# A change to a kernel

A Trainium2 kernel in Tile. Each change is traced through the code before it is run; then its result is given, and at the end why.

## The inputs

From the reference program:

~~~python
D_MODEL = 1024
BATCH = 1
SEQ = 1024
DEPTH = 1
ATT_HEADS = 8
HEAD_DIM = 64
D_ATT = ATT_HEADS * HEAD_DIM
Q_BLOCK = 128
ATT_SCALE = HEAD_DIM ** -0.5
FORGET_BIAS_MEAN = 2.0
D_CONV = 256
CONV_WIDTH = 31
POOL_WINDOWS = (2, 4, 8, 16)
N_POOL = len(POOL_WINDOWS)
POOL_GROUP = 64
D_POOL = N_POOL * POOL_GROUP
D_MIX = D_ATT + D_CONV + D_POOL
D_IN = 3 * D_ATT + ATT_HEADS + 2 * D_CONV + D_POOL
D_FF = 2816
FFN_CONV_WIDTH = 3
EPS = 1e-6
NEG = -1e30
kernel_name = 'hybrid_fox_conformer_pool_block'
_drawn_inputs = setup_inputs
def setup_inputs(seed: int = 0) -> dict:
    key = jax.random.key(seed)
    ks = jax.random.split(key, 20)
    f32 = jnp.float32
    L = DEPTH
    def nrm(k, shape, scale):
        return jax.random.normal(k, shape, f32) * scale
    return {
        'x': nrm(ks[0], (BATCH, SEQ, D_MODEL), 1.0),
        'norm1_g': 1.0 + nrm(ks[1], (L, D_MODEL), 0.02),
        'w_in': nrm(ks[2], (L, D_MODEL, D_IN), D_MODEL ** -0.5),
        'b_f': FORGET_BIAS_MEAN + nrm(ks[3], (L, ATT_HEADS), 0.5),
        'q_norm_g': 1.0 + nrm(ks[4], (L, HEAD_DIM), 0.02),
        'k_norm_g': 1.0 + nrm(ks[5], (L, HEAD_DIM), 0.02),
        'conv_dw_w': nrm(ks[6], (L, CONV_WIDTH, D_CONV), CONV_WIDTH ** -0.5),
        'conv_dw_b': nrm(ks[7], (L, D_CONV), 0.02),
        'conv_ln_g': 1.0 + nrm(ks[8], (L, D_CONV), 0.02),
        'conv_ln_b': nrm(ks[9], (L, D_CONV), 0.02),
        'conv_pw_w': nrm(ks[10], (L, D_CONV, D_CONV), D_CONV ** -0.5),
        'pool_w': nrm(ks[11], (L, N_POOL, POOL_GROUP, POOL_GROUP), POOL_GROUP ** -0.5),
        'pool_scale': 1.0 + nrm(ks[12], (L, D_POOL), 0.1),
        'w_out': nrm(ks[13], (L, D_MIX, D_MODEL), D_MIX ** -0.5),
        'norm2_g': 1.0 + nrm(ks[14], (L, D_MODEL), 0.02),
        'w_up': nrm(ks[15], (L, D_MODEL, 2 * D_FF), D_MODEL ** -0.5),
        'ffn_dw_w': nrm(ks[16], (L, FFN_CONV_WIDTH, 2 * D_FF), FFN_CONV_WIDTH ** -0.5),
        'w_down': nrm(ks[17], (L, D_FF, D_MODEL), D_FF ** -0.5),
    }
def setup_inputs(seed=0):
    import zlib
    import numpy as np
    out = dict(_drawn_inputs(seed))
    spreads = {}
    factors = {'norm1_g': 3.933,
     'q_norm_g': 8.0,
     'k_norm_g': 8.0,
     'conv_dw_b': 4.931,
     'conv_ln_g': 26.554,
     'conv_ln_b': 24.68,
     'norm2_g': 4.339}
    for name, (base, spread) in spreads.items():
        noise = np.random.default_rng([zlib.crc32(name.encode()), seed]).standard_normal(out[name].shape)
        drawn = base * np.exp(spread * noise) if base else spread * noise
        out[name] = __import__('jax').numpy.asarray(drawn.astype(out[name].dtype))
    for name, factor in factors.items():
        out[name] = (out[name] * factor).astype(out[name].dtype)
    return out
~~~

## The kernel

This version passes the check below.

~~~python
from contextlib import ExitStack
import concourse.bass as bass
import concourse.tile as tile
from concourse import mybir
from concourse.masks import make_identity
from concourse._compat import with_exitstack
F32 = mybir.dt.float32
F32R = mybir.dt.float32r
BF16 = mybir.dt.bfloat16
AF = mybir.ActivationFunctionType
ALU = mybir.AluOpType
AX = mybir.AxisListType
PSUM = bass.MemoryType.PSUM
P = 128
S = 1024
D = 1024
NT = S // P
KT = D // P
H = 8
DH = 64
D_IN = 2312
C_V, C_A, C_B, C_P = 1024, 1544, 1800, 2056
D_FF = 2816
NF = D_FF // P
CW = 31
PAD = CW - 1
EPS = 1e-6
BIG = 1e30
PC_G1, PC_CB, PC_LG, PC_LB, PC_PS = 0, 8, 10, 12, 14
PC_QG, PC_KG, PC_DW, PC_FW, PC_BF = 16, 17, 18, 80, 212
PC_N = 220
@with_exitstack
def tile_hybrid_block(ctx: ExitStack, tc: tile.TileContext, x: bass.AP, xT: bass.AP, prm: bass.AP,
                      g2: bass.AP, w_in: bass.AP, conv_pw: bass.AP, pool_w: bass.AP, w_out: bass.AP,
                      w_up: bass.AP, w_down: bass.AP, out: bass.AP):
    nc = tc.nc
    left = dict(side="left")
    right = dict(side="right")
    def split(dst_hi, dst_lo, src, lo=None):
        nc.scalar.copy(out=dst_hi, in_=src)
        (lo or nc.vector).tensor_tensor(out=dst_lo, in0=src, in1=dst_hi.bitcast(F32), op=ALU.subtract)
    def mm3(ps, a_hi, a_lo, b_hi, b_lo, first, last, more=False):
        nc.tensor.matmul(ps, a_hi, b_hi, start=first, stop=False, skip_group_check=more)
        nc.tensor.matmul(ps, a_hi, b_lo, start=False, stop=False, skip_group_check=more)
        nc.tensor.matmul(ps, a_lo, b_hi, start=False, stop=last, skip_group_check=more)
    const = ctx.enter_context(tc.tile_pool(name="const", bufs=1, **left))
    mxa = ctx.enter_context(tc.tile_pool(name="mxa", bufs=2, **left))
    s8 = ctx.enter_context(tc.tile_pool(name="s8", bufs=6, **right))
    par = const.tile([P, PC_N], F32, name="par")
    nc.sync.dma_start(out=par, in_=prm)
    def pc(col):
        return par[:, col:col + 1]
    ident = const.tile([P, P], F32, name="ident")
    make_identity(nc, ident)
    sel = const.tile([64, H], F32R, name="sel")
    nc.vector.tensor_tensor(out=sel, in0=ident[0:64, 0:8], in1=ident[0:64, 32:40], op=ALU.add)
    ident_b = const.tile([P, P], BF16, name="ident_b")
    nc.vector.tensor_copy(out=ident_b, in_=ident)
    mask_b = const.tile([P, P], BF16, name="mask_b")
    nc.gpsimd.memset(mask_b, 0.0)
    nc.gpsimd.affine_select(out=mask_b, in_=mask_b, pattern=[[-1, P]], compare_op=ALU.is_ge, fill=BIG, base=0,
                            channel_multiplier=1)
    nhalf = const.tile([P, H], F32, name="nhalf")
    nc.vector.memset(nhalf, -0.5)
    nqg = const.tile([P, 1], F32, name="nqg")
    nc.vector.tensor_scalar(out=nqg, in0=pc(PC_QG), scalar1=-(DH ** -0.5), scalar2=None, op0=ALU.mult)
    def rsqrt(dst, ss, n, cols):
        nc.gpsimd.tensor_scalar(out=dst, in0=ss, scalar1=1.0 / n, scalar2=EPS, op0=ALU.mult, op1=ALU.add)
        nc.gpsimd.tensor_tensor(out=dst, in0=dst, in1=nhalf[:, 0:cols], op=ALU.pow)
    cum_ctx = ExitStack()
    cumx = cum_ctx.enter_context(tc.tile_pool(name="cump", bufs=1, **right)).tile([64, S], F32R, name="cumx")
    rstd = const.tile([P, NT], F32, name="rstd")
    pa = ExitStack()
    hp = pa.enter_context(tc.tile_pool(name="hp", bufs=1, **left))
    wp = pa.enter_context(tc.tile_pool(name="wp", bufs=16, **left))
    tp_ = pa.enter_context(tc.tile_pool(name="tp_", bufs=3, **left))
    pa2 = ExitStack()
    rp = pa2.enter_context(tc.tile_pool(name="rp", bufs=5, **right))
    sp = pa2.enter_context(tc.tile_pool(name="sp", bufs=2, **right))
    psS_ctx = ExitStack()
    psS = psS_ctx.enter_context(tc.tile_pool(name="psS", bufs=2, space=PSUM))
    pmm = pa.enter_context(tc.tile_pool(name="pmm", bufs=4, space=PSUM))
    ptp = pa.enter_context(tc.tile_pool(name="ptp", bufs=2, space=PSUM))
    def raw(shape, name):
        t = rp.tile([P, 1056], F32, name=name, tag="raw")
        return t[0:shape[0], 0:shape[1]]
    def mmps():
        return pmm.tile([P, 512], F32, name="mm", tag="mm")
    def tpps():
        return ptp.tile([P, 512], F32, name="tp", tag="tp")
    hT = [[hp.tile([P, S], F32R, name=f"h{p}_{k}") for k in range(KT)] for p in "hl"]
    hhi, hlo = hT
    def load_xT(k):
        xr = raw((P, S), "xr")
        if k > 0:
            nc.sync.dma_start(out=xr, in_=xT[k * P:(k + 1) * P, :])
        for half in range(2):
            sl = slice(half * 512, half * 512 + 512)
            if k == 0:
                nc.sync.dma_start(out=xr[:, sl], in_=xT[0:P, sl])
            nc.scalar.activation(out=hhi[k][:, sl], in_=xr[:, sl], func=AF.Copy, scale=pc(PC_G1 + k))
            nc.vector.scalar_tensor_tensor(out=hlo[k][:, sl], in0=xr[:, sl], scalar=pc(PC_G1 + k),
                                           in1=hhi[k][:, sl].bitcast(F32), op0=ALU.mult, op1=ALU.subtract)
    wt = {}
    def load_w(k, c0, widths, lo=None):
        n = sum(widths)
        wr = raw((P, n), "wr")
        nc.sync.dma_start(out=wr, in_=w_in[k * P:(k + 1) * P, c0:c0 + n])
        o = 0
        for w in widths:
            t = wp.tile([P, 2, 264], F32R, name="w", tag="w")
            split(t[:, 0, 0:w], t[:, 1, 0:w], wr[:, o:o + w], lo)
            wt[(c0 + o, k)] = t
            o += w
    mcp = [mxa.tile([P, 4, 512], F32, name=f"mcp{g}", tag="mx") for g in range(2)]
    u = s8.tile([P, 2, 1056], F32, name="u", tag="s8")
    acc = s8.tile([P, 2, 1056], F32, name="acc", tag="s8")
    vv = [s8.tile([P, 2112], F32, name=f"v{i}", tag="s8")[:, 0:2048].rearrange("p (t c) -> p t c", t=NT)
          for i in range(2)]
    rb = s8.tile([P, 2112], F32, name="rb", tag="s8")[:, 0:S]
    put = s8.tile([P, 2, 1056], F32, name="pu", tag="s8")
    xst = [v.rearrange("p t c -> p (t c)")[:, a * D:(a + 1) * D] for v in vv for a in range(2)]
    pd = sp.tile([P, 2, 16], F32, name="pd", bufs=1)
    pw_hl = sp.tile([P, 2, 2, P], F32R, name="pw_hl", bufs=1)
    cw_hl = sp.tile([P, 2, 2, 256], F32R, name="cw_hl", bufs=1)
    fgt = sp.tile([P, NT, H], F32, name="fgt", bufs=1)
    nc.vector.memset(u[:, :, 0:PAD], 0.0)
    feats = [("b", 0), ("a", 0), ("b", 1), ("a", 1), ("p", 0), ("p", 1)]
    c_of = {"a": C_A, "b": C_B, "p": C_P}
    def feat_mm(ps, f, k, half):
        kind, i = f
        t = wt[(c_of[kind], k)]
        sl = slice(half * 512, half * 512 + 512)
        ws = slice(i * P, (i + 1) * P)
        mm3(ps, t[:, 0, ws], t[:, 1, ws], hhi[k][:, sl], hlo[k][:, sl], k == 0, k == KT - 1)
    def feat_evac(pss, f, half):
        kind, i = f
        sl = slice(half * 512, half * 512 + 512)
        if kind == "b":
            ub = u[:, i, PAD + half * 512:PAD + half * 512 + 512]
            nc.vector.tensor_tensor(out=ub, in0=pss, in1=rb[:, sl], op=ALU.mult)
            nc.scalar.activation(out=ub, in_=ub, func=AF.Sigmoid)
        if kind == "a":
            ua = u[:, i, PAD + half * 512:PAD + half * 512 + 512]
            ar = raw((P, 512), "ar")
            nc.vector.tensor_tensor(out=ar, in0=pss, in1=rb[:, sl], op=ALU.mult)
            nc.gpsimd.tensor_tensor(out=ua, in0=ar, in1=ua, op=ALU.mult)
        else:
            nc.vector.tensor_tensor(out=pu[i][:, 16 + half * 512:528 + half * 512], in0=pss, in1=rb[:, sl],
                                    op=ALU.mult)
    def x_stats(t):
        xt = xst[t % 4]
        nc.sync.dma_start(out=xt, in_=x[t * P:(t + 1) * P, :])
        nc.scalar.activation(out=xt, in_=xt, func=AF.Square, accum_out=ssq[:, t:t + 1])
    ones = sp.tile([P, P], F32, name="ones", bufs=1)
    nc.vector.memset(ones, 1.0)
    ssq = sp.tile([P, NT], F32, name="ssq", bufs=1)
    pu = []
    def row_bcast(half):
        ts = slice(half * 4, half * 4 + 4)
        rsqrt(rstd[:, ts], ssq[:, ts], D, 4)
        dg = acc[:, half, 0:512]
        for j in range(4):
            nc.vector.tensor_scalar(out=dg[:, j * P:(j + 1) * P], in0=ident,
                                    scalar1=rstd[:, half * 4 + j:half * 4 + j + 1], scalar2=None, op0=ALU.mult)
        ps = tpps()
        nc.tensor.matmul(ps, ones, dg, start=True, stop=True)
        nc.vector.tensor_copy(out=rb[:, half * 512:half * 512 + 512], in_=ps)
    def pool_work():
        pos = sp.tile([P, 16], F32, name="pos", bufs=1)
        nc.gpsimd.iota(pos, pattern=[[1, 16]], base=1, channel_multiplier=0,
                       allow_small_or_imprecise_dtypes=True)
        invw = sp.tile([P, 2], F32, name="invw", bufs=1)
        for g, w in enumerate((2, 4, 8, 16)):
            rows = slice((g % 2) * 64, (g % 2) * 64 + 64)
            nc.vector.tensor_scalar(out=pd[rows, g // 2, :], in0=pos[rows], scalar1=float(w), scalar2=None,
                                    op0=ALU.min)
            nc.vector.memset(invw[rows, g // 2:g // 2 + 1], 1.0 / w)
        nc.vector.reciprocal(out=pd, in_=pd)
        for i in range(2):
            cur = pu[i]
            for s in range(2 if i == 0 else 4):
                sh = 1 << s
                last = s == (1 if i == 0 else 3)
                nxt = raw((P, 1056), "pn")
                nc.vector.memset(nxt[:, 0:16], 0.0)
                rows = slice(64, P) if last else slice(0, P)
                nc.vector.tensor_tensor(out=nxt[rows, 16:16 + S], in0=cur[rows, 16:16 + S],
                                        in1=cur[rows, 16 - sh:16 - sh + S], op=ALU.add)
                if last:
                    nc.vector.tensor_copy(out=nxt[0:64, 16:16 + S], in_=cur[0:64, 16:16 + S])
                cur = nxt
                yield
            ui = pu[i][:, 16:16 + S]
            m16 = sp.tile([P, 16], F32, name="m16")
            nc.vector.tensor_tensor(out=m16, in0=cur[:, 16:32], in1=pd[:, i, :], op=ALU.mult)
            nc.vector.tensor_tensor(out=m16, in0=m16, in1=ui[:, 0:16], op=ALU.subtract)
            d = raw((P, S), "d")
            nc.vector.scalar_tensor_tensor(out=d, in0=cur[:, 16:16 + S], scalar=invw[:, i:i + 1], in1=ui,
                                           op0=ALU.mult, op1=ALU.subtract)
            nc.vector.tensor_copy(out=d[:, 0:16], in_=m16)
            yield
            for half in range(2):
                dhl = sp.tile([P, 2, 512], F32R, name="dhl", tag="shl")
                split(dhl[:, 0], dhl[:, 1], d[:, half * 512:half * 512 + 512])
                ps = tpps()
                mm3(ps, pw_hl[:, 0, i, :], pw_hl[:, 1, i, :], dhl[:, 0], dhl[:, 1], True, True)
                nc.vector.tensor_scalar(out=mcp[half][:, 2 + i, :], in0=ps, scalar1=pc(PC_PS + i), scalar2=None,
                                        op0=ALU.mult)
                yield
    def taps(c):
        for half in range(2):
            o = half * 512
            a = acc[:, c, o:o + 512]
            nc.vector.tensor_scalar(out=a, in0=u[:, c, o:o + 512], scalar1=pc(PC_DW + c * CW),
                                    scalar2=pc(PC_CB + c), op0=ALU.mult, op1=ALU.add)
            yield
            for j in range(1, CW):
                nc.vector.scalar_tensor_tensor(out=a, in0=u[:, c, o + j:o + j + 512],
                                               scalar=pc(PC_DW + c * CW + j), in1=a, op0=ALU.mult, op1=ALU.add)
                yield
    def conv_tail(half):
        o = half * 512
        yt = raw((P, S), "y").rearrange("p (t c) -> p t c", t=4)
        for t in range(4):
            ps = tpps()
            for c in range(2):
                nc.tensor.transpose(out=ps[:, c * P:(c + 1) * P], in_=acc[:, c, o + t * P:o + (t + 1) * P],
                                    identity=ident)
            st = sp.tile([P, 6], F32, name="st")
            nc.vector.bn_stats(out=st, in_=ps[:, 0:256])
            mv = sp.tile([P, 2], F32, name="mv")
            nc.vector.bn_aggr(out=mv, in_=st)
            rs = sp.tile([P, 1], F32, name="rs")
            rsqrt(rs, mv[:, 1:2], 1.0, 1)
            nc.vector.tensor_scalar(out=yt[:, t, :], in0=ps[:, 0:256], scalar1=mv[:, 0:1], scalar2=rs, op0=ALU.subtract,
                                    op1=ALU.mult)
            yield
        shl = []
        for c in range(2):
            ps = tpps()
            for t in range(4):
                nc.tensor.transpose(out=ps[:, t * P:(t + 1) * P], in_=yt[:, t, c * P:(c + 1) * P], identity=ident)
            sf = raw((P, 512), "sf")
            nc.scalar.activation(out=sf, in_=ps, func=AF.Silu, scale=pc(PC_LG + c), bias=pc(PC_LB + c))
            s_ = sp.tile([P, 2, 512], F32R, name="s_", tag="shl")
            split(s_[:, 0], s_[:, 1], sf)
            shl.append(s_)
            yield
        for n in range(2):
            ps = tpps()
            for c in range(2):
                mm3(ps, cw_hl[:, 0, c, n * P:(n + 1) * P], cw_hl[:, 1, c, n * P:(n + 1) * P],
                    shl[c][:, 0], shl[c][:, 1], c == 0, c == 1)
            nc.vector.tensor_copy(out=mcp[half][:, n, :], in_=ps)
            yield
    def side_work():
        yield from taps(0)
        yield from taps(1)
        yield from conv_tail(0)
        yield from conv_tail(1)
        yield from pool_work()
    bg = side_work()
    def step(n):
        for _ in range(n):
            next(bg, None)
    early, late = feats[:2], feats[2:]
    fps = {(f, half): mmps() if f[0] == "a" else psS.tile([P, 512], F32, name="s", tag="s")
           for f in early for half in range(2)}
    for k in range(KT):
        load_w(k, C_A, (256, 256))
        load_xT(k)
        for f in early:
            for half in range(2):
                feat_mm(fps[f, half], f, k, half)
    for t in range(NT):
        x_stats(t)
    for k in range(KT):
        load_w(k, C_P, (256,), nc.gpsimd)
    pu += [put[:, i, :] for i in range(2)]
    for i in range(2):
        nc.vector.memset(pu[i][:, 0:16], 0.0)
    for half in range(2):
        row_bcast(half)
    for f in early:
        for half in range(2):
            feat_evac(fps[f, half], f, half)
    for f in late:
        for half in range(2):
            ps = mmps()
            for k in range(KT):
                feat_mm(ps, f, k, half)
            feat_evac(ps, f, half)
            step(7)
    cwr = raw((P, 512), "cwr").rearrange("p (c n) -> p c n", c=2)
    nc.sync.dma_start(out=cwr, in_=conv_pw.rearrange("(c p) n -> p c n", p=P))
    split(cw_hl[:, 0], cw_hl[:, 1], cwr)
    pwr = raw((P, 256), "pwr").rearrange("p (c n) -> p c n", c=2)
    nc.vector.memset(pwr, 0.0)
    for g in range(4):
        ps_ = slice((g % 2) * 64, (g % 2) * 64 + 64)
        nc.sync.dma_start(out=pwr[ps_, g // 2, (g % 2) * 64:(g % 2) * 64 + 64], in_=pool_w[g])
    split(pw_hl[:, 0], pw_hl[:, 1], pwr)
    tok_chunks = [(C_V, 256), (C_V + 256, 264), (0, 256), (512, 256), (256, 256), (768, 256)]
    qk = {}
    def tok_mm(c0, w, t):
        ps = mmps()
        ts = slice(t * P, (t + 1) * P)
        for k in range(KT):
            w_ = wt[(c0, k)]
            mm3(ps[:, 0:w], hhi[k][:, ts], hlo[k][:, ts], w_[:, 0, 0:w], w_[:, 1, 0:w], k == 0, k == KT - 1)
        return ps
    def gate_cumsum():
        fz = sp.tile([P, NT * H], F32, name="fz", bufs=1)
        z = fgt.rearrange("p t h -> p (t h)")
        nc.vector.scalar_tensor_tensor(out=fz, in0=z, scalar=-1.0, in1=z, op0=ALU.mult, op1=ALU.max)
        nc.scalar.activation(out=fz, in_=fz, func=AF.Exp, scale=-1.0)
        nc.vector.tensor_scalar(out=fz, in0=fz, scalar1=1.0, scalar2=None, op0=ALU.add)
        nc.scalar.activation(out=fz, in_=fz, func=AF.Ln)
        nc.vector.scalar_tensor_tensor(out=fz, in0=z, scalar=0.0, in1=fz, op0=ALU.min, op1=ALU.subtract)
        lf = raw((H, S), "lf")
        for half in range(2):
            ps = tpps()
            for j in range(4):
                t = half * 4 + j
                nc.tensor.transpose(out=ps[0:H, j * P:(j + 1) * P], in_=fz[:, t * H:(t + 1) * H], identity=ident)
            nc.vector.tensor_copy(out=lf[:, half * 512:half * 512 + 512], in_=ps[0:H, :])
        cum = raw((H, S), "cum")
        nc.vector.tensor_tensor_scan(out=cum, data0=lf, data1=lf, initial=0.0, op0=ALU.add, op1=ALU.min)
        nc.vector.memset(cumx.bitcast(F32), 0.0)
        nc.vector.tensor_copy(out=cumx[0:H], in_=cum)
        nc.vector.tensor_tensor(out=cumx[32:32 + H], in0=cum, in1=cumx[0:H].bitcast(F32), op=ALU.subtract)
    qkT = {}
    qkp_ctx = ExitStack()
    rows = [slice(0, 64), slice(64, 128)]
    def prep_pair(pr, bank):
        ch, off = pr // 2, (pr % 2) * P
        tl = []
        for e in range(2):
            tl.append([qkp.tile([P, S], F32R, name=n, tag=n) for n in ("qT", "kh", "kl")])
            qkT[2 * pr + e] = tl[e]
        for src in range(2):
            for half in range(2):
                ps = bank()
                sl = slice(half * 512, half * 512 + 512)
                for j in range(4):
                    nc.tensor.transpose(out=ps[:, j * P:(j + 1) * P],
                                        in_=qk[src, ch][:, half * 4 + j, off:off + P], identity=ident)
                for e in range(2):
                    r, o = rows[e], rows[1 - e]
                    qT, kh, kl = tl[e]
                    hi, lo, gain = (qT, qT, nqg[r]) if src == 0 else (kh, kl, par[r, PC_KG:PC_KG + 1])
                    ro = o if src == 0 else r
                    nc.scalar.activation(out=hi[r, sl], in_=ps[r, :], func=AF.Copy, scale=gain)
                    nc.vector.scalar_tensor_tensor(out=lo[ro, sl], in0=ps[r, :], scalar=gain,
                                                   in1=hi[r, sl].bitcast(F32), op0=ALU.mult, op1=ALU.subtract)
                    if src == 1:
                        for t in (kh, kl):
                            nc.sync.dma_start(out=t[o, sl].bitcast(F32), in_=t[r, sl].bitcast(F32))
                yield
    for k in range(KT):
        load_w(k, C_V, (256, 264), nc.gpsimd)
    for ci, (c0, w) in enumerate(tok_chunks):
        if ci >= 2:
            dst = s8.tile([P, 2112], F32, name="qk", tag="s8")[:, 0:2048].rearrange("p (t c) -> p t c", t=NT)
            qk[ci % 2, (ci - 2) // 2] = dst
        if ci == 4:
            for _ in bg:
                pass
            pa2.close()
            qkp = qkp_ctx.enter_context(tc.tile_pool(name="qkp", bufs=3, **right))
            bg = prep_pair(0, tpps)
        for t in range(NT):
            ps = tok_mm(c0, w, t)
            if ci + 2 < len(tok_chunks):
                load_w(t, tok_chunks[ci + 2][0], (256,), nc.gpsimd)
            if ci < 2:
                nc.scalar.activation(out=vv[ci][:, t, :], in_=ps[:, 0:256], func=AF.Copy, scale=rstd[:, t:t + 1])
                if ci == 1:
                    nc.vector.scalar_tensor_tensor(out=fgt[:, t, :], in0=ps[:, 256:264],
                                                   scalar=rstd[:, t:t + 1],
                                                   in1=par[:, PC_BF:PC_BF + H], op0=ALU.mult, op1=ALU.add)
                step(3)
            else:
                sq = tp_.tile([P, DH], F32, name="sq")
                ss = tp_.tile([P, 4], F32, name="ss")
                for e in range(4):
                    nc.scalar.activation(out=sq, in_=ps[:, e * DH:(e + 1) * DH], func=AF.Square,
                                         scale=rstd[:, t:t + 1], accum_out=ss[:, e:e + 1])
                rsqrt(ss, ss, DH, 4)
                nc.gpsimd.tensor_scalar(out=ss, in0=ss, scalar1=rstd[:, t:t + 1], scalar2=None, op0=ALU.mult)
                nc.vector.tensor_tensor(out=dst[:, t, :].rearrange("p (h d) -> p h d", d=DH),
                                        in0=ps[:, 0:256].rearrange("p (h d) -> p h d", d=DH),
                                        in1=ss[:, :, None].broadcast_to([P, 4, DH]), op=ALU.mult)
                step(3 if ci < 4 else 1)
        if ci == 1:
            gate_cumsum()
    for _ in bg:
        pass
    pa.close()
    mxb = ctx.enter_context(tc.tile_pool(name="mxb", bufs=4, **left))
    matt = [mxb.tile([P, 4, 512], F32, name=f"matt{g}", tag="mx") for g in range(2)]
    pb = ExitStack()
    bp = pb.enter_context(tc.tile_pool(name="bp", bufs=2, **left))
    psT = pb.enter_context(tc.tile_pool(name="psT", bufs=3, space=PSUM))
    psX = pb.enter_context(tc.tile_pool(name="psX", bufs=1, space=PSUM))
    psF = pb.enter_context(tc.tile_pool(name="psF", bufs=2, space=PSUM))
    def xbank():
        return psX.tile([P, 512], F32, name="px", tag="px")
    def fbank():
        return psF.tile([P, 512], F32, name="f", tag="f")
    hd = {}
    def prep_head(h):
        vhl = bp.tile([P, NT, P], F32R, name="vhl")
        src = vv[h // 4][:, :, (h % 4) * DH:(h % 4) * DH + DH]
        split(vhl[:, :, 0:DH], vhl[:, :, DH:P], src, nc.gpsimd)
        ck = bp.tile([P, S], F32, name="ck")
        for half in range(2):
            ps = fbank()
            sl = slice(half * 512, half * 512 + 512)
            nc.tensor.matmul(ps, sel[:, h:h + 1].broadcast_to([64, P]), cumx[:, sl], start=True, stop=True)
            nc.scalar.copy(out=ck[:, sl], in_=ps)
        hd[h] = (vhl, ck)
    pr_t = {}
    def scores(h, g):
        qT, kh, kl = qkT[h]
        vhl, ck = hd[h]
        for i in (2 * g, 2 * g + 1):
            n = (i + 1) * P
            pt = bp.tile([P, 256 * (g + 1)], F32, name=f"p{g}", bufs=2)
            m = bp.tile([P, 2], F32, name="m", bufs=8)
            init = 3e38
            for c0 in range(0, n, 512):
                c1 = min(n, c0 + 512)
                ps = psS.tile([P, 512], F32, name="s", tag="s")
                for b, part in enumerate((kh, kl)):
                    nc.tensor.matmul(ps[:, 0:c1 - c0], qT[:, i * P:(i + 1) * P], part[:, c0:c1], start=b == 0,
                                     stop=b == 1 and c1 < n)
                if c1 == n:
                    nc.tensor.matmul(ps[:, n - P - c0:n - c0], ident_b, mask_b, start=False, stop=True)
                mc = m[:, c0 // 512:c0 // 512 + 1]
                nc.vector.tensor_tensor_reduce(out=pt[:, c0:c1], in0=ps[:, 0:c1 - c0], in1=ck[:, c0:c1], scale=1.0,
                                               scalar=init, op0=ALU.add, op1=ALU.min, accum_out=mc)
                init = mc
            l = bp.tile([P, 2], F32, name="l", bufs=8)
            nc.scalar.activation(out=pt[:, 0:n], in_=pt[:, 0:n], func=AF.Exp, scale=-1.0, bias=init,
                                 accum_out=l[:, 0:1])
            nc.vector.reciprocal(out=l[:, 1:2], in_=l[:, 0:1])
            nc.gpsimd.tensor_tensor(out=pt[:, 0:n], in0=pt[:, 0:n], in1=l[:, 1:2].broadcast_to([P, n]), op=ALU.mult)
            pr_t[h, i] = pt
    def values(h, g):
        vhl, ck = hd[h]
        p0, p1 = pr_t[h, 2 * g], pr_t[h, 2 * g + 1]
        po = xbank()
        for jj in range(g + 1):
            ps = psT.tile([P, 512], F32, name="t", tag="t")
            j0, j1 = 2 * jj, 2 * jj + 1
            srcs = [(p0, j0), (p1, j0), (p1, j1)] if jj == g else [(p0, j0), (p1, j0), (p0, j1), (p1, j1)]
            for a, (p, j) in enumerate(srcs):
                nc.tensor.transpose(out=ps[:, a * P:(a + 1) * P], in_=p[:, j * P:(j + 1) * P], identity=ident)
            n = len(srcs) * P
            pt = bp.tile([P, 2, 512], F32R, name="pt", bufs=4)
            split(pt[:, 0, 0:n], pt[:, 1, 0:n], ps[:, 0:n])
            c = 512 - n if jj == g else 0
            for b in range(2):
                if jj == 0 and b == 1:
                    pt0 = pt
                else:
                    nc.tensor.matmul(po[:, 0:256], vhl[:, j0, :], pt[:, b, 0:256], start=jj + b == 0, stop=False)
                nc.tensor.matmul(po[:, c:256], vhl[:, j1, :], pt[:, b, 256:n], start=False, stop=False)
        nc.tensor.matmul(po[:, 0:256], vhl[:, 0, :], pt0[:, 1, 0:256], start=False, stop=True)
        r = slice((h % 2) * 64, (h % 2) * 64 + 64)
        tmp = bp.tile([P, 256], F32, name="at")
        nc.scalar.copy(out=tmp[r, :], in_=po[64:128, 0:256])
        o = (g % 2) * 256
        nc.vector.tensor_tensor(out=matt[g // 2][r, h // 2, o:o + 256], in0=po[0:64, 0:256], in1=tmp[r, :], op=ALU.add)
    x2 = [None] * 4
    wo = {}
    def load_wo(half, k0, pool, bufs=2):
        sl = slice(half * 512, half * 512 + 512)
        for a in range(2):
            t = s8.tile([P, 2112], F32R, name="wo", tag="s8")[:, 0:2048].rearrange("p (k a n) -> p k a n", k=2, a=2)
            for b in range(2):
                k = k0 + 2 * a + b
                wr = pool.tile([P, 512], F32, name="wor", bufs=bufs)
                nc.sync.dma_start(out=wr, in_=w_out[k * P:(k + 1) * P, sl])
                split(t[:, b, 0], t[:, b, 1], wr, nc.gpsimd)
                wo[k, half] = t[:, b]
    def x2_slice(t, half):
        return x2[t // 2][:, (t % 2) * D + half * 512:(t % 2) * D + half * 512 + 512]
    def mix_mm(ps, m, half, k0):
        for n in range(4):
            w = wo[k0 + n, half]
            mm3(ps, m[:, 0, n, :], m[:, 1, n, :], w[:, 0], w[:, 1], n == 0, n == 3)
    def mix_out(g, half):
        for t in range(4 * g, 4 * g + 4):
            m = bp.tile([P, 2, 4, P], F32R, name="ms", bufs=1)
            o = (t % 4) * P
            split(m[:, 0], m[:, 1], mcp[g][:, :, o:o + P], nc.gpsimd)
            xr = bp.tile([P, 512], F32, name="wor")
            sl = slice(half * 512, half * 512 + 512)
            nc.sync.dma_start(out=xr, in_=x[t * P:(t + 1) * P, sl])
            ps = fbank()
            mix_mm(ps, m, half, 4)
            nc.vector.tensor_tensor(out=x2_slice(t, half), in0=ps, in1=xr, op=ALU.add)
            yield
    def mix_work():
        x2[0] = mxb.tile([P, 2048], F32, name="x2", tag="mx")
        x2[1] = mxb.tile([P, 2048], F32, name="x2", tag="mx")
        load_wo(0, 4, bp)
        yield from mix_out(0, 0)
        while not prep_done[0]:
            yield
        load_wo(1, 4, bp)
        yield from mix_out(0, 1)
        x2[2] = mxa.tile([P, 2048], F32, name="x2", tag="mx")
        x2[3] = s8.tile([P, 2112], F32, name="x2s", tag="s8")[:, 0:2048]
        yield from mix_out(1, 0)
        load_wo(0, 0, bp)
        yield from mix_out(1, 1)
    prep_done = [False]
    fill = mix_work()
    stages = [(h, g) for h in range(H) for g in (3, 0, 2, 1)]
    LOOK = 3
    prep_head(0)
    for st in stages[:LOOK]:
        scores(*st)
    pp = None
    for n, (h, g) in enumerate(stages):
        if n % 4 == 0 and h + 1 < H:
            prep_head(h + 1)
        if n + LOOK < len(stages):
            scores(*stages[n + LOOK])
        if n % 8 == 1 and h + 2 < H:
            pp = prep_pair(h // 2 + 1, fbank)
        if pp is not None:
            next(pp, None)
            prep_done[0] |= h == 5 and n % 8 == 7
        values(h, g)
        if n >= 4 and (n % 2 == 0 or prep_done[0]):
            next(fill, None)
    for _ in fill:
        pass
    pb.close()
    psS_ctx.close()
    qkp_ctx.close()
    cum_ctx.close()
    mlp = ExitStack()
    hp2 = mlp.enter_context(tc.tile_pool(name="hp2", bufs=8, **left))
    wx = mlp.enter_context(tc.tile_pool(name="wx", bufs=1, **left))
    ps_ctx = ExitStack()
    psE = ps_ctx.enter_context(tc.tile_pool(name="psE", bufs=1, space=PSUM))
    pcx = ExitStack()
    cp = pcx.enter_context(tc.tile_pool(name="cp", bufs=2, **left))
    psC = pcx.enter_context(tc.tile_pool(name="psC", bufs=2, space=PSUM))
    psD = pcx.enter_context(tc.tile_pool(name="psD", bufs=2, space=PSUM))
    x2d = tc.dram_tile([NT, P, D], F32, name="x2d")
    gd = tc.dram_tile([NF, P, S], F32, name="gd")
    def slot(pool, tag, name, dtype=F32):
        n = 2112 if tag == "s8" else 2048
        return pool.tile([P, n], dtype, name=name, tag=tag)[:, 0:2048].rearrange("p (q n) -> p q n", q=4)
    def hx(name, dtype=F32):
        return slot(hp2, "hx", name, dtype)
    hq = {q: hx(f"h{q}") for q in ("11", "21")}
    T = {q: (hx(f"t{q}h", F32R), hx(f"t{q}l", F32R)) for q in ("11", "21")}
    hq.update({q: hx(f"h{q}") for q in ("12", "22")})
    g2b = cp.tile([P, D], F32, name="g2b", bufs=1)
    nc.sync.dma_start(out=g2b, in_=g2)
    ms = {}
    def mix_att(t, half):
        g, o = t // 4, (t % 4) * P
        if half == 0:
            ms[t] = cp.tile([P, 2, 4, P], F32R, name="ms", bufs=3)
            split(ms[t][:, 0], ms[t][:, 1], matt[g][:, :, o:o + P])
        ps = psC.tile([P, 512], F32, name="c", tag="c")
        mix_mm(ps, ms[t], half, 0)
        xs = x2_slice(t, half)
        nc.vector.tensor_tensor(out=xs, in0=ps, in1=xs, op=ALU.add)
    raws, hl = {}, {}
    def load_up(f):
        raws[f] = slot(wx, "wx", "wur")
        nc.sync.dma_start(out=raws[f], in_=w_up[f].rearrange("p q k n -> p q (k n)"))
    def split_raw(f):
        hi = slot(mxb, "mx", "wuh", F32R)
        lo = slot(mxb, "mx", "wul", F32R)
        split(hi[:, 0:3], lo[:, 0:3], raws[f][:, 0:3])
        hl[f] = [(hi, lo)]
    SKEW = 2
    load_up(0)
    load_wo(1, 0, cp, 4)
    for t in range(SKEW):
        mix_att(t, 0)
    for t in range(NT):
        mix_att(t, 1)
        if t + SKEW < NT:
            mix_att(t + SKEW, 0)
        xh = cp.tile([P, D], F32, name="xh")
        xs = x2[t // 2][:, (t % 2) * D:(t % 2) * D + D]
        nc.gpsimd.dma_start(out=x2d[t], in_=xs)
        ss = cp.tile([P, 1], F32, name="ss2")
        nc.scalar.activation(out=xh, in_=xs, func=AF.Square, accum_out=ss)
        rsqrt(ss, ss, D, 1)
        nc.vector.scalar_tensor_tensor(out=xh, in0=xs, scalar=ss, in1=g2b, op0=ALU.mult, op1=ALU.mult)
        for q in range(2):
            ps = psD.tile([P, 512], F32, name="d", tag="d")
            for j in range(4):
                nc.tensor.transpose(out=ps[:, j * P:(j + 1) * P], in_=xh[:, (q * 4 + j) * P:(q * 4 + j + 1) * P],
                                    identity=ident)
            ts = slice((t % 4) * P, (t % 4) * P + P)
            pq = ps.rearrange("p (k n) -> p k n", k=4)
            quad = f"{q + 1}{t // 4 + 1}"
            if quad in T:
                hi, lo = T[quad]
                split(hi[:, :, ts], lo[:, :, ts], pq)
            nc.scalar.copy(out=hq[quad][:, :, ts], in_=pq)
        if t == 3:
            split_raw(0)
    pcx.close()
    ep = mlp.enter_context(tc.tile_pool(name="ep", bufs=4, **left))
    psO = ps_ctx.enter_context(tc.tile_pool(name="psO", bufs=1, space=PSUM))
    def ex(name, dtype=F32):
        return slot(ep, "ep", name, dtype)
    def sub(out, a, b):
        nc.vector.tensor_tensor(out=out, in0=a, in1=b, op=ALU.subtract)
    ws = {}
    def add_sums(f):
        r = raws[f]
        s = ws[f] = ex("ws")
        nc.vector.tensor_tensor(out=s[:, 0], in0=r[:, 3], in1=r[:, 2], op=ALU.add)
        sub(s[:, 1], s[:, 0], r[:, 0])
        sub(s[:, 2], r[:, 0], r[:, 3])
        sub(s[:, 3], r[:, 1], s[:, 1])
    def split_sums(f):
        hi, lo = ex("wsh", F32R), ex("wsl", F32R)
        split(hi, lo, ws[f])
        hl[f].append((hi, lo))
    def prod(ps, side, i, q, first, last):
        (hi, lo), (th, tl) = side, T[q]
        for k in range(4):
            ks = slice(k * P, k * P + P)
            mm3(ps, hi[:, i, ks], lo[:, i, ks], th[:, k], tl[:, k], first and k == 0, last and k == 3, True)
    def taps3(ac, us, e, f):
        w0 = PC_FW + (e * NF + f) * 3
        nc.scalar.activation(out=ac, in_=us, func=AF.Copy, scale=pc(w0 + 2))
        for j in (1, 2):
            nc.vector.scalar_tensor_tensor(out=ac[:, j:S], in0=us[:, 0:S - j], scalar=pc(w0 + 2 - j), in1=ac[:, j:S],
                                           op0=ALU.mult, op1=ALU.add)
    def make_T(q, src, pool, tag):
        hi, lo = slot(pool, tag, f"t{q}h", F32R), slot(pool, tag, f"t{q}l", F32R)
        split(hi, lo, src)
        T[q] = (hi, lo)
    def up(f):
        pool = (psE, psO)[f % 2]
        b1, b2, b3 = [pool.tile([P, 512], F32, name=n, tag=n) for n in ("b1", "b2", "b3")]
        raw_hl = hl[f][0]
        u = ex("u").rearrange("p (e h) n -> p e (h n)", e=2)
        ug, uv = u[:, 0], u[:, 1]
        h0, h1 = slice(0, 512), slice(512, 1024)
        prod(b1, raw_hl, 0, "11", True, True)
        nc.scalar.copy(out=ug[:, h0], in_=b1)
        prod(b2, raw_hl, 1, "21", True, True)
        nc.vector.tensor_tensor(out=ug[:, h0], in0=ug[:, h0], in1=b2, op=ALU.add)
        if f == 0:
            add_sums(0)
            split_sums(0)
            sub(hq["11"], hq["12"], hq["11"])
            make_T("1", hq["11"], s8, "s8")
            sub(hq["11"], hq["22"], hq["11"])
            make_T("2", hq["11"], s8, "s8")
            sub(hq["12"], hq["22"], hq["12"])
            make_T("3", hq["12"], s8, "s8")
            make_T("22", hq["22"], mxa, "mx")
            sub(hq["21"], hq["21"], hq["11"])
            make_T("4", hq["21"], hp2, "hx")
        sums = hl[f][1]
        prod(b1, sums, 1, "2", False, True)
        nc.scalar.copy(out=ug[:, h1], in_=b1)
        prod(b3, sums, 0, "1", True, True)
        nc.scalar.copy(out=uv[:, h1], in_=b3)
        if f + 1 < NF:
            load_up(f + 1)
            split_raw(f + 1)
            add_sums(f + 1)
        prod(b1, sums, 2, "3", False, True)
        nc.vector.tensor_tensor(out=uv[:, h1], in0=uv[:, h1], in1=b1, op=ALU.add)
        prod(b3, sums, 3, "22", False, True)
        nc.vector.tensor_tensor(out=ug[:, h1], in0=ug[:, h1], in1=b3, op=ALU.add)
        if f + 1 < NF:
            split_sums(f + 1)
        a = hx("ac").rearrange("p (e h) n -> p e (h n)", e=2)
        taps3(a[:, 0], ug, 0, f)
        nc.scalar.activation(out=a[:, 0], in_=a[:, 0], func=AF.Silu)
        prod(b1, raw_hl, 2, "4", False, True)
        nc.scalar.copy(out=uv[:, h0], in_=b1)
        taps3(a[:, 1], uv, 1, f)
        nc.gpsimd.tensor_tensor(out=a[:, 1], in0=a[:, 1], in1=a[:, 0], op=ALU.mult)
        nc.gpsimd.dma_start(out=gd[f], in_=a[:, 1])
    for f in range(NF):
        up(f)
    ps_ctx.close()
    NH = NF // 2
    psX = mlp.enter_context(tc.tile_pool(name="psX", bufs=1, space=PSUM, reuse_waits="tile"))
    X = [psX.tile([P, 512], F32, name=f"x{t}") for t in range(4)]
    Y = [psX.tile([P, 512], F32, name=f"y{t}") for t in range(4)]
    halves = (slice(0, 512), slice(512, 1024))
    def ga(dst, q, n):
        f = n + NH * (q[1] == "2")
        nc.sync.dma_start(out=dst, in_=gd[f][:, halves[q[0] == "2"]])
    def wb(dst, q, n):
        f = n + NH * (q[0] == "2")
        nc.sync.dma_start(out=dst, in_=w_down[f * P:(f + 1) * P, halves[q[1] == "2"]])
    def raw4(n):
        return slot(*((wx, "wx") if n % 3 == 0 else (ep, "ep")), "dr")
    def packed(per, count, names):
        got = []
        for n in range(count):
            if n % per == 0:
                pool, tag = next(names)
                cur = slot(pool, tag, "res")
            w = 4 // per
            got.append(cur[:, (n % per) * w:(n % per) * w + w])
        return got
    homes = iter([(s8, "s8")] * 6 + [(hp2, "hx")] * 8 + [(mxa, "mx")] * 2 + [(ep, "ep")] * 2)
    def load_acc(th, dh):
        t = slot(*next(homes), "acc")
        for j in range(4):
            nc.sync.dma_start(out=t[:, j], in_=x2d[th * 4 + j][:, halves[dh]])
        return t
    def add_to(acc, banks):
        for t in range(4):
            with tc.high_priority():
                nc.vector.tensor_tensor(out=acc[:, t], in0=acc[:, t], in1=banks[t], op=ALU.add)
    def store(acc, th, dh):
        for t in range(4):
            nc.gpsimd.dma_start(out=out[(th * 4 + t) * P:(th * 4 + t + 1) * P, halves[dh]], in_=acc[:, t])
    def step_mm(banks, h, i, first, last):
        hi, lo = h
        for t in range(4):
            ts = slice(t * P, t * P + P)
            mm3(banks[t], hi[:, i, ts], lo[:, i, ts], hi[:, i + 1], lo[:, i + 1], first, last, True)
    def hilo():
        return slot(mxb, "mx", "dh", F32R), slot(mxb, "mx", "dl", F32R)
    raw_t, st, ab, a11 = {}, [], [], []
    def load(p, n):
        r = raw_t[p, n] = slot(*raw_home[len(raw_t) % 3], "dr")
        if p == "a":
            ga(r[:, 0], "11", n)
            wb(r[:, 1], "11", n)
            ga(r[:, 2], "12", n)
            wb(r[:, 3], "21", n)
        elif p == "b":
            ga(r[:, 0], "22", n)
            ga(ab[n][:, 0], "21", n)
            wb(r[:, 1], "11", n)
            wb(ab[n][:, 1], "12", n)
            ga(a11[n][:, 0], "11", n)
            wb(r[:, 2], "22", n)
        elif p == "c":
            ga(r[:, 0], "12", n)
            wb(r[:, 1], "22", n)
        else:
            ga(r[:, 0], "22", n)
            wb(r[:, 1], "21", n)
    def prep(p, n):
        r = raw_t[p, n]
        if p == "b":
            nc.vector.tensor_tensor(out=r[:, 0], in0=r[:, 0], in1=ab[n][:, 0], op=ALU.add)
            sub(r[:, 1], ab[n][:, 1], r[:, 1])
            sub(st[n][:, 0], r[:, 0], a11[n][:, 0])
            sub(st[n][:, 1], r[:, 2], r[:, 1])
        elif p == "c":
            sub(r[:, 0], r[:, 0], st[n][:, 0])
            sub(ab[n][:, 0], a11[n][:, 0], ab[n][:, 0])
            sub(ab[n][:, 1], r[:, 1], ab[n][:, 1])
        elif p == "d":
            sub(r[:, 1], r[:, 1], st[n][:, 1])
        h = hilo()
        if p == "a":
            split(h[0], h[1], r)
        elif p == "d":
            split(h[0][:, 0:2], h[1][:, 0:2], r[:, 0:2])
        else:
            split(h[0][:, 0:2], h[1][:, 0:2], st[n] if p == "b" else ab[n])
            split(h[0][:, 2:4], h[1][:, 2:4], r[:, 0:2])
        return h
    raw_home = ((wx, "wx"), (ep, "ep"), (ep, "ep"))
    steps = [(p, n) for p in "abcd" for n in range(NH)]
    AHEAD, ready = 2, None
    for i in range(-AHEAD, len(steps)):
        if i == 0:
            st += packed(2, NH, homes)
            ab += packed(2, NH, homes)
            a11 += packed(4, NH, homes)
        if 0 <= i + AHEAD < len(steps):
            load(*steps[i + AHEAD])
        if 0 <= i + 1 < len(steps):
            ready = prep(*steps[i + 1])
        if i < 0:
            h = ready
            continue
        p, n = steps[i]
        if (p, n) == ("a", NH - 4):
            acc11 = load_acc(0, 0)
        if (p, n) == ("b", NH - 4):
            acc12 = load_acc(0, 1)
            acc22 = load_acc(1, 1)
        if (p, n) == ("d", 0):
            homes = iter([(s8, "s8")])
            acc21 = load_acc(1, 0)
        last = n == NH - 1
        step_mm(X, h, 0, (p, n) == ("a", 0), last)
        if p != "d":
            step_mm(Y, h, 2, n == 0 and p in "ab", last)
        h = ready
        if last:
            if p == "a":
                add_to(acc11, X)
                add_to(acc11, Y)
                store(acc11, 0, 0)
            elif p == "b":
                add_to(acc12, X)
                add_to(acc22, Y)
            elif p == "c":
                add_to(acc22, X)
                store(acc22, 1, 1)
                add_to(acc12, Y)
                store(acc12, 0, 1)
            else:
                add_to(acc21, X)
                store(acc21, 1, 0)
    mlp.close()
_INS = ["x", "xT", "prm", "g2", "w_in", "conv_pw", "pool_w", "w_out", "w_up", "w_down"]
_OUTS = [((1024, 1024), "float32")]
def _layout(i):
    import numpy as np
    def cols(a):
        return np.asarray(a).reshape(-1, P).T
    x = np.asarray(i["x"])[0]
    prm = np.concatenate([
        cols(i["norm1_g"][0]), cols(i["conv_dw_b"][0]), cols(i["conv_ln_g"][0]), cols(i["conv_ln_b"][0]),
        cols(i["pool_scale"][0]),
        cols(np.tile(np.asarray(i["q_norm_g"][0]), 2)), cols(np.tile(np.asarray(i["k_norm_g"][0]), 2)),
        np.asarray(i["conv_dw_w"][0]).reshape(CW, 2, P).transpose(2, 1, 0).reshape(P, 2 * CW),
        np.asarray(i["ffn_dw_w"][0]).reshape(3, 2 * NF, P).transpose(2, 1, 0).reshape(P, 6 * NF),
        np.tile(np.asarray(i["b_f"][0])[None], (P, 1)),
    ], axis=1)
    return {
        "x": x,
        "xT": x.T,
        "prm": prm,
        "g2": np.tile(np.asarray(i["norm2_g"][0])[None], (P, 1)),
        "w_in": np.asarray(i["w_in"])[0],
        "conv_pw": np.asarray(i["conv_pw_w"])[0],
        "pool_w": np.asarray(i["pool_w"])[0],
        "w_out": np.asarray(i["w_out"])[0],
        "w_up": np.asarray(i["w_up"])[0].reshape(2, 4, P, 2, NF, P)[
            np.array([0, 1, 1, 0]), :, :, np.array([0, 0, 1, 1])].transpose(3, 2, 0, 1, 4),
        "w_down": np.asarray(i["w_down"])[0],
    }
def kernel(**inputs):
    import numpy as _np
    import concourse.bacc as _bacc
    import concourse.tile as _tile
    from concourse import mybir as _mybir
    from concourse.bass_utils import run_bass_kernel_spmd as _run
    laid = _layout(inputs)
    nc = _bacc.Bacc("TRN2", target_bir_lowering=False, num_devices=1)
    arrays, args = {}, []
    for name in _INS:
        a = _np.ascontiguousarray(laid[name])
        arrays[f"in_{name}_dram"] = a
        args.append(nc.dram_tensor(f"in_{name}_dram", a.shape, _mybir.dt.from_np(a.dtype), kind="ExternalInput").ap())
    for i, (shape, dtype) in enumerate(_OUTS):
        dt = _mybir.dt.from_np(_np.dtype(dtype))
        args.append(nc.dram_tensor(f"out_{i}_dram", shape, dt, kind="ExternalOutput").ap())
    with _tile.TileContext(nc, schedule_with_timeline_sim=True) as tc:
        tile_hybrid_block(tc, *args)
    r = _run(nc, [arrays], core_ids=[0])
    got = tuple(r.results[0][f"out_{i}_dram"] for i in range(len(_OUTS)))
    return got[0].reshape(1, S, D)
~~~

## The check

Each version is built for the chip and then run in the instruction-level simulator with its race detector on. The run must end, and the outputs must be finite and agree with the reference within bounds. A version can fail by a data race, a semaphore race, a deadlock, NaN or inf, wrong values, a read of memory that it has not written, or a refusal by the build. The simulator fills memory that was never written with NaN and refuses most reads of bytes that still belong to an earlier tile. Tile gives a tile its slot at its first write; tiles of one tag take their slots in the order in which the code first writes them, while other ready work may be reordered; a deadlock over slots is found when the kernel is built.

## Change 1, to the kernel above

~~~diff
--- before.py
+++ after.py
@@ -563,7 +563,10 @@
         return slot(hp2, "hx", name, dtype)
     hq = {q: hx(f"h{q}") for q in ("11", "21")}
     T = {q: (hx(f"t{q}h", F32R), hx(f"t{q}l", F32R)) for q in ("11", "21")}
-    hq.update({q: hx(f"h{q}") for q in ("12", "22")})
+    hq.update({q: hx(f"h{q}") for q in ("2", "3")})
+    T["22"] = (slot(s8, "s8", "t22h", F32R), slot(mxa, "mx", "t22l", F32R))
+    def sub(out, a, b):
+        nc.vector.tensor_tensor(out=out, in0=a, in1=b, op=ALU.subtract)
     g2b = cp.tile([P, D], F32, name="g2b", bufs=1)
     nc.sync.dma_start(out=g2b, in_=g2)
     ms = {}
@@ -601,18 +604,28 @@
         nc.scalar.activation(out=xh, in_=xs, func=AF.Square, accum_out=ss)
         rsqrt(ss, ss, D, 1)
         nc.vector.scalar_tensor_tensor(out=xh, in0=xs, scalar=ss, in1=g2b, op0=ALU.mult, op1=ALU.mult)
+        ts = slice((t % 4) * P, (t % 4) * P + P)
+        pq = []
         for q in range(2):
             ps = psD.tile([P, 512], F32, name="d", tag="d")
             for j in range(4):
                 nc.tensor.transpose(out=ps[:, j * P:(j + 1) * P], in_=xh[:, (q * 4 + j) * P:(q * 4 + j + 1) * P],
                                     identity=ident)
-            ts = slice((t % 4) * P, (t % 4) * P + P)
-            pq = ps.rearrange("p (k n) -> p k n", k=4)
-            quad = f"{q + 1}{t // 4 + 1}"
-            if quad in T:
+            pq.append(ps.rearrange("p (k n) -> p k n", k=4))
+        if t < 4:
+            for q, quad in enumerate(("11", "21")):
                 hi, lo = T[quad]
-                split(hi[:, :, ts], lo[:, :, ts], pq)
-            nc.scalar.copy(out=hq[quad][:, :, ts], in_=pq)
+                split(hi[:, :, ts], lo[:, :, ts], pq[q])
+                nc.scalar.copy(out=hq[quad][:, :, ts], in_=pq[q])
+        else:
+            t1, t2, t3, t4 = [hq[q][:, :, ts] for q in ("11", "2", "3", "21")]
+            nc.scalar.copy(out=t3, in_=pq[0])
+            sub(t1, pq[0], t1)
+            hi, lo = T["22"]
+            split(hi[:, :, ts], lo[:, :, ts], pq[1])
+            sub(t2, pq[1], t1)
+            sub(t3, pq[1], t3)
+            sub(t4, t4, t2)
         if t == 3:
             split_raw(0)
     pcx.close()
@@ -620,8 +633,6 @@
     psO = ps_ctx.enter_context(tc.tile_pool(name="psO", bufs=1, space=PSUM))
     def ex(name, dtype=F32):
         return slot(ep, "ep", name, dtype)
-    def sub(out, a, b):
-        nc.vector.tensor_tensor(out=out, in0=a, in1=b, op=ALU.subtract)
     ws = {}
     def add_sums(f):
         r = raws[f]
@@ -663,14 +674,9 @@
         if f == 0:
             add_sums(0)
             split_sums(0)
-            sub(hq["11"], hq["12"], hq["11"])
+            make_T("2", hq["2"], s8, "s8")
             make_T("1", hq["11"], s8, "s8")
-            sub(hq["11"], hq["22"], hq["11"])
-            make_T("2", hq["11"], s8, "s8")
-            sub(hq["12"], hq["22"], hq["12"])
-            make_T("3", hq["12"], s8, "s8")
-            make_T("22", hq["22"], mxa, "mx")
-            sub(hq["21"], hq["21"], hq["11"])
+            make_T("3", hq["3"], s8, "s8")
             make_T("4", hq["21"], hp2, "hx")
         sums = hl[f][1]
         prod(b1, sums, 1, "2", False, True)
@@ -786,6 +792,7 @@
     raw_home = ((wx, "wx"), (ep, "ep"), (ep, "ep"))
     steps = [(p, n) for p in "abcd" for n in range(NH)]
     AHEAD, ready = 2, None
+    order = ctx.enter_context(tc.manual_schedule(engines={mybir.EngineType.SP}))
     for i in range(-AHEAD, len(steps)):
         if i == 0:
             st += packed(2, NH, homes)
~~~

### Trace

1. The diff, hunk by hunk.
 - Tile setup: `hq` "12" and "22" become "2" and "3", two `hx` tiles in place of two. `T["22"]` is created early, its high half in pool `s8` (tag `s8`), its low half in `mxa` (tag `mx`). `sub` moves up.
 - Token loop: both `psD` banks of a token tile are filled before evacuation. Tiles t < 4 fill T11/T21 and hq 11/21. Tiles t >= 4 form the differences directly and write `T["22"]`.
 - The later `sub` definition is removed.
 - `up(0)`: the whole-tile subs and `make_T("22", ..., mxa, "mx")` go. The order is now "2", "1", "3" in `s8`, then "4" in `hx`.
 - Down projection: `tc.manual_schedule(engines={...SP})` is entered before the step loop.

2. Arithmetic of the token loop. The old code formed t1 = h12 - h11, t2 = h22 - t1, t3 = h22 - h12 and t4 = h21 - t2. At t = 4 (ts 0:128), t3 gets h12, `sub(t1, pq[0], t1)` gives h12 - h11, `sub(t2, pq[1], t1)` gives h22 - t1, `sub(t3, pq[1], t3)` gives h22 - h12, and `sub(t4, t4, t2)` gives h21 - t2. At t = 7 the same happens on columns 384:512. The values agree, and columns of hq 11/21 were written at t - 4 by `nc.scalar.copy`.

3. Could an updated tile be read under its old meaning? `up(0)` reads T["11"] and T["21"], separate F32R tiles split at t < 4, and `make_T` takes hq "2", "11", "3" and "21" after the loop. No reader of the plain h11 or h21 remains after t = 4.

4. Operand legality. Each `sub` has at most one PSUM input (`pq[0]` or `pq[1]`), within the PSUM page's limit of one PSUM tensor for VectorE. Writes go to SBUF in fp32, or F32R through `split`. The [P,4,128] views of `pq` and of the quadrant tiles match.

5. PSUM: `psD` has bufs=2, and a token tile now holds both banks together. The next tile's first transpose waits for the release of the first bank, whose readers (copy and sub) depend only on that bank and on finished SBUF data. That wait is satisfiable. Banks in all: psE 3, psC 2, psD 2 = 7 of 8, unchanged.

6. `hx` slots: hq11, hq21, four T halves, hq2 and hq3 make 8 of 8. In `up(0)`, `make_T("4")` needs two more, and hq "2", "11" and "3" are finished once their own splits are done. Those slots suffice, provided those splits can be made, which step 8 examines.

7. `s8` and `mxa` during the token loop. The `mxa` tiles are mcp0, mcp1 and x2[2]; x2[2] follows mcp0, and mcp1 is last read by `mix_out(1, 1)`. So `t22l` gets mcp1's slot at t = 4. In `s8` (bufs=6) there are `x2s`, two `wo` tiles from `load_wo(0, 0)` and two from `load_wo(1, 0, cp, 4)`, in all 5, plus `t22h` = 6. `t22h` is declared before `load_wo(1, 0)` but first written after it, at t = 4. Slots go at first write, and six fit, so the loop itself can complete.

8. `s8` in `up(0)`. Does the pool still hold what is asked of it? After the loop x2s and all four `wo` tiles are finished (x2 has gone to `x2d`, and the mix matmuls are done), which frees five slots. `t22h` stays. By `make_T`, `hi, lo = slot(pool, tag, ...), slot(pool, tag, ...)`, each call takes two tiles:
 - `make_T("2", ..., s8, "s8")`: t2h, t2l; live 3.
 - `make_T("1", ..., s8, "s8")`: t1h, t1l; live 5.
 - `make_T("3", ..., s8, "s8")`: t3h makes 6, t3l would make 7.
 The pool is `s8 = ... bufs=6`. Formerly the same three calls gave exactly 6, because T22 lay wholly in `mxa`. Now one half of T22 has been added to `s8`, while x2[2]'s freed `mxa` slot takes nothing in this phase.

9. Can any of the six be released before t3l's first write? The readers are in every `up(f)`: `prod(b1, sums, 1, "2", ...)`, `prod(b3, sums, 0, "1", ...)`, `prod(b3, sums, 3, "22", ...)` and `prod(b1, sums, 2, "3", ...)`, for f = 0 to 21. So t22h, t2h, t2l, t1h, t1l and t3h are released only after f = 21's matmuls.

10. Could reordering bring f = 21's reads ahead of t3l? The write of t3l comes before `prod(..., "3")` at f = 0, which reads `tl` through `mm3`. That product feeds `uv[:, h1]` of the `u` tile and finishes use of `b1` in `psE` (bufs=1). At f = 2, `b1` again needs that bank, so it waits for f = 0's product. The `u` tile also sits in `ep` with 4 slots and is not released before `taps3` on `uv`. f = 21 is in `psO`, where f = 1's `b1` likewise waits for its own "3" product, so f = 3 onward is blocked too. The cycle closes: t3l waits for a release, the release waits for f = 21, f = 21 waits for f = 1, and f = 1 waits for t3l.

11. Remaining places. `make_T("4")` and its `hx` slots stand after the failure. For the SP ordering, what `manual_schedule` does inside is not shown. The SP transfers there are loads in code order, whose writers (gd, x2d) are on the GpSimd queue and precede them. No verdict rests on it.

12. Weighing. Values, operand rules and PSUM use all hold. The certain fault is seven simultaneously live `s8` tiles against six slots, met at t3l's first write on every schedule. It is an allocation wait that can never be satisfied rather than a shortage of pool bytes, as pool sizes are unchanged. The forecast is that the scheduler will find a deadlock over slots while the kernel is built.

Verdict before the run: it deadlocks (chance of passing: 3 in 100).

### Result

The version deadlocked.

~~~text
DeadlockException: Deadlock detected!
Tile t3l_5947 (needed by I-5949, InstTensorTensor from kernel.py::41) is waiting for a slot of tag 's8' of pool 's8' (bufs=6); all of that tag's slots are held by t1h_5942, t1l_5943, t22h_5426, t2h_5938, t2l_5939, t3h_5946.
Tile wsh_6017 (needed by I-6019, InstTensorCopy from kernel.py::40) is waiting for a slot of tag 'ep' of pool 'ep' (bufs=4); all of that tag's slots are held by u_5902, ws_5986, wsh_5934, wsl_5935.
Tile wur_6220 (needed by I-6221, InstDMACopy from kernel.py::585) is waiting for a slot of tag 'wx' of pool 'wx' (bufs=1); all of that tag's slots are held by wur_6100.
Tile wuh_6102 (needed by I-6104, InstTensorCopy from kernel.py::40) is waiting for a slot of tag 'mx' of pool 'mxb' (bufs=4); all of that tag's slots are held by wuh_5700, wuh_5982, wul_5701, wul_5983.
If the tiles on a line above must be live at the same time, raise bufs= for their tag or give some of them another tag.
  line 883, in kernel: with _tile.TileContext(nc, schedule_with_timeline_sim=True) as tc:
~~~

## Trying a fix

Steps 8 and 9 found this: t3l_5947 waits on the message's first line behind t1h, t1l, t2h, t2l, t3h and t22h in `s8`. A repair needs one tile moved; the `mxa` slot freed by x2[2] sits idle beside t22l, so t3l goes there.

~~~diff
--- before.py
+++ after.py
@@ -677,5 +677,6 @@
             make_T("2", hq["2"], s8, "s8")
             make_T("1", hq["11"], s8, "s8")
-            make_T("3", hq["3"], s8, "s8")
+            T["3"] = (slot(s8, "s8", "t3h", F32R), slot(mxa, "mx", "t3l", F32R))
+            split(T["3"][0], T["3"][1], hq["3"])
             make_T("4", hq["21"], hp2, "hx")
         sums = hl[f][1]
~~~

`s8` then holds t22h, t2h, t2l, t1h, t1l and t3h, six of six; `mxa` holds t22l and t3l, two of two. x2[2] ends with token tile 5, so t3l's wait can be met. The down projection takes both pools only after these readers finish. The remaining risk is the SP order under `manual_schedule`, which the first deadlock could have hidden; its slot waits, recounted, all look satisfiable. Chance of passing: 85 in 100.

The patched version passed the check.

The passing run confirms that one tile fewer in `s8` lets the build and the simulated run end with right values; the version was not run on a chip. The patch cures the fault and gives up no part of the change: the early `T["22"]`, the differences in the token loop and the SP `manual_schedule` all remain. It costs only the second `mxa` slot, occupied by t3l through `up(21)`.

## Why change 1 failed

The deciding rule is that a slot is reused only after its tile's last reader. It decides the case in the loop over `up(f)`, whose first trip needs t3l while its last trip still reads the other six tiles. Before the change, `make_T("22", hq["22"], mxa, "mx")` kept both halves of quadrant 22 out of `s8`, which left room there for the three pairs.

On a chip. The build stops while the instructions are being ordered, so no program exists and nothing reaches a chip.

The trace in hindsight. The forecast was right, by the right cause. Step 8 decided it with its count, step 9 showed that none of the six tiles is released before f = 21, and step 10 closed the cycle. Two sentences on the way are false, without effect on the verdict. Step 10 says that the "3" product finishes use of `b1`, but `prod(b1, raw_hl, 2, "4", False, True)` uses the same bank later in the trip; f = 2 still waits behind both. Step 3 says that no reader of the plain h11 or h21 remains after t = 4, but `sub(t1, pq[0], t1)` and `sub(t4, t4, t2)` read their remaining columns at t = 5 to 7, each before overwriting them.

Step 10 argued through the `b1` banks. The message shows a nearer stop as well: the `wsh` tile made for f = 1 finds `ep` held by u, ws, wsh and wsl. Step 8's remark that `x2[2]`'s `mxa` slot "takes nothing in this phase" names the room that the patched version uses.

Step 11 left `manual_schedule` open, its body not being printed. The patched version keeps it and passes the check, so it causes no failure there.

To carry over. When a change moves a long-lived tile, or one half of a pair, to another pool tag, add up every tile of that tag that stays live through the same loop, and compare the sum with `bufs` up to the last allocation made before the loop's first trip can finish.
